# Cached key and value loads of the sample attention brought forward: new placement of the staging buffers in W, reordered query stage, and a later wait for the x1 stores

A Trainium2 kernel in raw Bass, reviewed for correctness before it was run.

## The reference

~~~python
import jax, jax.numpy as jnp
from jax import lax
import numpy as np
D_MODEL = 1024
BATCH = 1
SEQ = 2048
DEPTH = 1
DEC_BATCH = 8
DEC_SEQ = 16
PAST_LEN = 128
CHUNK = 64
D_CONV = 512
CONV_WIDTH = 31
D_SG = 512
SG_HEADS = 4
SG_HEAD_DIM = D_SG // SG_HEADS
SG_CHUNK = 128
D_MIX = D_CONV + D_SG
N_MEM = 256
X_HEADS = 4
X_HEAD_DIM = D_MODEL // X_HEADS
N_GROUPS = 4
EXPERTS_PER_GROUP = 8
N_EXPERTS = N_GROUPS * EXPERTS_PER_GROUP
TOP_K = 2
D_EXPERT = 512
MOE_BLOCK = 128
EPS = 1e-6
kernel_name = "hybrid_conv_sgmlp_memxattn_hmoe_stream_step"
def rms_norm(x, g):
    xf = x.astype(jnp.float32)
    y = xf * lax.rsqrt(jnp.mean(xf * xf, axis=-1, keepdims=True) + EPS)
    return (y * g.astype(jnp.float32)).astype(x.dtype)
def layer_norm(x, g, b):
    xf = x.astype(jnp.float32)
    mu = jnp.mean(xf, axis=-1, keepdims=True)
    var = jnp.mean(jnp.square(xf - mu), axis=-1, keepdims=True)
    y = (xf - mu) * lax.rsqrt(var + EPS) * g.astype(jnp.float32) + b.astype(jnp.float32)
    return y.astype(x.dtype)
def conformer_conv(a_in, a_gate, hist, conv_w, conv_b, ln_g, ln_b):
    a = a_in * jax.nn.sigmoid(a_gate)
    ext = jnp.concatenate([hist.astype(a.dtype), a], axis=1)
    y = lax.conv_general_dilated(
        ext, conv_w[:, None, :].astype(ext.dtype), window_strides=(1,), padding='VALID',
        dimension_numbers=('NWC', 'WIO', 'NWC'), feature_group_count=D_CONV)
    y = jax.nn.silu(layer_norm(y + conv_b.astype(y.dtype), ln_g, ln_b))
    return y, ext[:, -(CONV_WIDTH - 1):]
def spatial_gate(u, v, w_s, b_s):
    B, T, _ = v.shape
    L = min(T, SG_CHUNK)
    mask = jnp.tril(jnp.ones((L, L), dtype=bool))
    w = jnp.where(mask, w_s[:, :L, :L], 0).astype(v.dtype)
    vc = v.reshape(B, T // L, L, SG_HEADS, SG_HEAD_DIM)
    s = jnp.einsum('hij,bcjhd->bcihd', w, vc) + b_s[:, :L].T[:, :, None].astype(v.dtype)
    return u * s.reshape(B, T, D_SG)
def memory_kv(mem, g_mem, w_mk, w_mv):
    B = mem.shape[0]
    m = rms_norm(mem, g_mem)
    k = (m @ w_mk).reshape(B, N_MEM, X_HEADS, X_HEAD_DIM)
    v = (m @ w_mv).reshape(B, N_MEM, X_HEADS, X_HEAD_DIM)
    return k, v
def memory_attend(h, mem_k, mem_v, w_xq, w_xo):
    B, T, _ = h.shape
    q = (h @ w_xq).reshape(B, T, X_HEADS, X_HEAD_DIM)
    s = jnp.einsum('bqhd,bkhd->bhqk', q, mem_k.astype(q.dtype)).astype(jnp.float32) * (X_HEAD_DIM ** -0.5)
    p = jax.nn.softmax(s, axis=-1).astype(q.dtype)
    o = jnp.einsum('bhqk,bkhd->bqhd', p, mem_v.astype(q.dtype)).reshape(B, T, D_MODEL)
    return o @ w_xo
def routed_experts(t, expert, w_eg, w_eu, w_ed):
    n, D = t.shape
    a = n * TOP_K
    flat = expert.reshape(-1)
    order = jnp.argsort(flat)
    sorted_e = flat[order]
    counts = jnp.bincount(flat, length=N_EXPERTS)
    padded = (counts + MOE_BLOCK - 1) // MOE_BLOCK * MOE_BLOCK
    pad_end = jnp.cumsum(padded)
    pad_start = pad_end - padded
    start = jnp.cumsum(counts) - counts
    slot = pad_start[sorted_e] + jnp.arange(a, dtype=jnp.int32) - start[sorted_e]
    n_blocks = -(-a // MOE_BLOCK) + N_EXPERTS
    token_of_slot = jnp.full((n_blocks * MOE_BLOCK,), n, jnp.int32).at[slot].set((order // TOP_K).astype(jnp.int32))
    block_expert = jnp.minimum(
        jnp.searchsorted(pad_end, jnp.arange(n_blocks, dtype=jnp.int32) * MOE_BLOCK, side='right'), N_EXPERTS - 1)
    xs = jnp.concatenate([t, jnp.zeros((1, D), t.dtype)], axis=0)[token_of_slot].reshape(n_blocks, MOE_BLOCK, D)
    def expert_block(args):
        xb, e = args
        return (jax.nn.silu(xb @ w_eg[e]) * (xb @ w_eu[e])) @ w_ed[e]
    ys = lax.map(expert_block, (xs, block_expert)).reshape(-1, D)
    slot_of_assign = jnp.zeros((a,), jnp.int32).at[order].set(slot)
    return ys[slot_of_assign].reshape(n, TOP_K, D)
def hier_moe(h, w_rg, b_rg, w_re, b_re, w_eg, w_eu, w_ed):
    B, T, D = h.shape
    t = h.reshape(-1, D)
    lg = (t @ w_rg).astype(jnp.float32) + b_rg.astype(jnp.float32)
    p_g = jax.nn.softmax(lg, axis=-1)
    g_idx = jnp.argmax(lg, axis=-1)
    g_w = jnp.take_along_axis(p_g, g_idx[:, None], axis=1)
    le = jnp.einsum('nd,gde->nge', t, w_re).astype(jnp.float32) + b_re.astype(jnp.float32)
    le = jnp.take_along_axis(le, g_idx[:, None, None], axis=1)[:, 0]
    top_v, top_i = lax.top_k(le, TOP_K)
    gate = g_w * jax.nn.softmax(top_v, axis=-1)
    expert = (g_idx[:, None] * EXPERTS_PER_GROUP + top_i).astype(jnp.int32)
    y = routed_experts(t, expert, w_eg, w_eu, w_ed)
    return jnp.einsum('nk,nkd->nd', gate.astype(t.dtype), y).reshape(B, T, D)
def trunk_layer(x, conv_hist, mem_k, mem_v, g_mix, w_in, conv_w, conv_b, ln_conv_g, ln_conv_b, ln_v_g, ln_v_b,
                w_sg, b_sg, w_out, g_xattn, w_xq, w_xo, g_ffn, w_rg, b_rg, w_re, b_re, w_eg, w_eu, w_ed):
    h = rms_norm(x, g_mix)
    z = h @ w_in
    a_in, a_gate, u, v = jnp.split(z, [D_CONV, 2 * D_CONV, 2 * D_CONV + D_SG], axis=-1)
    a_out, new_hist = conformer_conv(a_in, a_gate, conv_hist, conv_w, conv_b, ln_conv_g, ln_conv_b)
    v = layer_norm(v, ln_v_g, ln_v_b)
    b_out = spatial_gate(u, v, w_sg, b_sg)
    x = x + jnp.concatenate([a_out, b_out], axis=-1) @ w_out
    x = x + memory_attend(rms_norm(x, g_xattn), mem_k, mem_v, w_xq, w_xo)
    x = x + hier_moe(rms_norm(x, g_ffn), w_rg, b_rg, w_re, b_re, w_eg, w_eu, w_ed)
    return x, new_hist, v
def setup_inputs(seed: int = 0) -> dict:
    key = jax.random.key(seed)
    ks = iter(jax.random.split(key, 40))
    def nrm(shape, scale):
        return jax.random.normal(next(ks), shape, jnp.float32) * scale
    def gain(shape):
        return 1.0 + nrm(shape, 0.02)
    return {
        "x_prompt": nrm((BATCH, SEQ, D_MODEL), 1.0),
        "x_sample": nrm((DEC_BATCH, DEC_SEQ, D_MODEL), 1.0),
        "mem_prompt": nrm((BATCH, N_MEM, D_MODEL), 1.0),
        "state_conv": nrm((DEPTH, DEC_BATCH, CONV_WIDTH - 1, D_CONV), 0.5),
        "cache_mem_k": nrm((DEPTH, DEC_BATCH, N_MEM, X_HEADS, X_HEAD_DIM), 1.0),
        "cache_mem_v": nrm((DEPTH, DEC_BATCH, N_MEM, X_HEADS, X_HEAD_DIM), 1.0),
        "g_mix": gain((DEPTH, D_MODEL)),
        "w_in": nrm((DEPTH, D_MODEL, 2 * D_CONV + 2 * D_SG), D_MODEL ** -0.5),
        "conv_w": nrm((DEPTH, CONV_WIDTH, D_CONV), CONV_WIDTH ** -0.5),
        "conv_b": nrm((DEPTH, D_CONV), 0.02),
        "ln_conv_g": gain((DEPTH, D_CONV)),
        "ln_conv_b": nrm((DEPTH, D_CONV), 0.02),
        "ln_v_g": gain((DEPTH, D_SG)),
        "ln_v_b": nrm((DEPTH, D_SG), 0.02),
        "w_sg": nrm((DEPTH, SG_HEADS, SG_CHUNK, SG_CHUNK), SG_CHUNK ** -0.5),
        "b_sg": 1.0 + nrm((DEPTH, SG_HEADS, SG_CHUNK), 0.1),
        "w_out": nrm((DEPTH, D_MIX, D_MODEL), D_MIX ** -0.5),
        "g_mem": gain((DEPTH, D_MODEL)),
        "w_mk": nrm((DEPTH, D_MODEL, D_MODEL), D_MODEL ** -0.5),
        "w_mv": nrm((DEPTH, D_MODEL, D_MODEL), D_MODEL ** -0.5),
        "g_xattn": gain((DEPTH, D_MODEL)),
        "w_xq": nrm((DEPTH, D_MODEL, D_MODEL), D_MODEL ** -0.5),
        "w_xo": nrm((DEPTH, D_MODEL, D_MODEL), D_MODEL ** -0.5),
        "g_ffn": gain((DEPTH, D_MODEL)),
        "w_router_group": nrm((DEPTH, D_MODEL, N_GROUPS), D_MODEL ** -0.5),
        "b_router_group": nrm((DEPTH, N_GROUPS), 0.01),
        "w_router_expert": nrm((DEPTH, N_GROUPS, D_MODEL, EXPERTS_PER_GROUP), D_MODEL ** -0.5),
        "b_router_expert": nrm((DEPTH, N_GROUPS, EXPERTS_PER_GROUP), 0.01),
        "w_expert_gate": nrm((DEPTH, N_EXPERTS, D_MODEL, D_EXPERT), D_MODEL ** -0.5),
        "w_expert_up": nrm((DEPTH, N_EXPERTS, D_MODEL, D_EXPERT), D_MODEL ** -0.5),
        "w_expert_down": nrm((DEPTH, N_EXPERTS, D_EXPERT, D_MODEL), D_EXPERT ** -0.5),
        "g_final": gain((D_MODEL,)),
    }
def reference(x_prompt, x_sample, mem_prompt, state_conv, cache_mem_k, cache_mem_v, g_mix, w_in, conv_w, conv_b,
              ln_conv_g, ln_conv_b, ln_v_g, ln_v_b, w_sg, b_sg, w_out, g_mem, w_mk, w_mv, g_xattn, w_xq, w_xo,
              g_ffn, w_router_group, b_router_group, w_router_expert, b_router_expert, w_expert_gate,
              w_expert_up, w_expert_down, g_final):
    xp = x_prompt
    xs = x_sample
    conv_p, conv_s, mk_p, mv_p, sgv_s = [], [], [], [], []
    for i in range(DEPTH):
        lw = (g_mix[i], w_in[i], conv_w[i], conv_b[i], ln_conv_g[i], ln_conv_b[i], ln_v_g[i], ln_v_b[i],
              w_sg[i], b_sg[i], w_out[i], g_xattn[i], w_xq[i], w_xo[i], g_ffn[i], w_router_group[i],
              b_router_group[i], w_router_expert[i], b_router_expert[i], w_expert_gate[i], w_expert_up[i],
              w_expert_down[i])
        k_p, v_p = memory_kv(mem_prompt, g_mem[i], w_mk[i], w_mv[i])
        hist0 = jnp.zeros((xp.shape[0], CONV_WIDTH - 1, D_CONV), xp.dtype)
        xp, hist_p, _ = trunk_layer(xp, hist0, k_p, v_p, *lw)
        xs, hist_s, v_s = trunk_layer(xs, state_conv[i], cache_mem_k[i], cache_mem_v[i], *lw)
        conv_p.append(hist_p)
        conv_s.append(hist_s)
        mk_p.append(k_p)
        mv_p.append(v_p)
        sgv_s.append(v_s)
    y_prompt = rms_norm(xp, g_final)
    y_sample = rms_norm(xs, g_final)
    new_state_conv_prompt = jnp.stack(conv_p)
    new_state_conv_sample = jnp.stack(conv_s)
    new_cache_mem_k_prompt = jnp.stack(mk_p)
    new_cache_mem_v_prompt = jnp.stack(mv_p)
    new_state_sg_v_sample = jnp.stack(sgv_s)
    return (y_prompt, y_sample, new_state_conv_prompt, new_state_conv_sample, new_cache_mem_k_prompt,
            new_cache_mem_v_prompt, new_state_sg_v_sample)
_drawn_inputs = setup_inputs
def setup_inputs(seed=0):
    import zlib
    import numpy as np
    out = dict(_drawn_inputs(seed))
    spreads = {}
    factors = {'conv_b': 2.861,
     'ln_conv_g': 3.999,
     'ln_conv_b': 2.869,
     'ln_v_g': 2.89,
     'ln_v_b': 2.861,
     'g_mem': 2.876,
     'g_xattn': 8.0,
     'g_ffn': 2.717,
     'b_router_group': 5.112,
     'b_router_expert': 5.61,
     'g_final': 2.9}
    for name, (base, spread) in spreads.items():
        noise = np.random.default_rng([zlib.crc32(name.encode()), seed]).standard_normal(out[name].shape)
        drawn = base * np.exp(spread * noise) if base else spread * noise
        out[name] = __import__('jax').numpy.asarray(drawn.astype(out[name].dtype))
    for name, factor in factors.items():
        out[name] = (out[name] * factor).astype(out[name].dtype)
    return out
~~~

## The kernel before

This version passed the check below.

Parts that the change does not touch are left out, as marked.

~~~python
from contextlib import ExitStack, contextmanager
import numpy as np
import concourse.bass as bass
from concourse import mybir
F32 = mybir.dt.float32
I32 = mybir.dt.int32
U32 = mybir.dt.uint32
ALU = mybir.AluOpType
ACT = mybir.ActivationFunctionType
X = mybir.AxisListType.X
P = 128
D = 1024
KD = D // P
NT = 17
PT = 16
SEQS, SLEN = 8, 16
DC = 512
CG = DC // P
TAPS = 31
HIST = TAPS - 1
HEADS, HD = 4, 256
NMEM = 256
SCALE = HD ** -0.5
NG, EPG, NE = 4, 8, 32
DE = 512
KE = DE // P
TOK = NT * P
PAIRS = 2 * TOK
CAP = TOK
LANES = 2
HALF = P // LANES
EPL = NE // LANES
REG = CAP + P
EARLY = 11
STEPS_MIN = PAIRS // P
STEPS_MAX = (PAIRS - EPL) // HALF + EPL + 1
EXPERT_COLS = 3 * 4096
SLOTS = 3
EPS = 1e-6
LOW = -3.0e38
# ... lines 41 to 63 left out
def build(nc, I, O):
# ... lines 65 to 80 left out
    with top:
        def alloc(stack):
            def sb(name, shape, dt=F32):
                return stack.enter_context(nc.sbuf_tensor(name, shape, dt))
            def pb(name, shape, dt=F32):
                return stack.enter_context(nc.psum_tensor(name, shape, dt))
            def sem(name):
                handle = stack.enter_context(nc.semaphore(name))
# ... lines 89 to 93 left out
        mixb_d = nc.dram_tensor("mixb_scratch", [NT, P, DC], F32, kind="Internal").ap()
        x1_d = nc.dram_tensor("x1_scratch", [NT, P, D], F32, kind="Internal").ap()
        x2_d = nc.dram_tensor("x2_scratch", [NT + 1, P, D], F32, kind="Internal").ap()
        h3_d = nc.dram_tensor("h3_scratch", [TOK + P, D], F32, kind="Internal").ap()
        table_d = nc.dram_tensor("table_scratch", [NE * REG, 2], F32, kind="Internal").ap()
        ident = sb("ident", [P, P])
        ones = sb("ones", [P, P])
        mhalf = sb("mhalf", [P, 1])
# ... lines 102 to 107 left out
        W = sb("W", [P, SLOTS * EXPERT_COLS])
        w_in = [W[:, 4096 * i:4096 * i + 4096].rearrange("p (k n) -> p k n", k=KD) for i in range(4)]
        w_out = W[:, 16384:24576].rearrange("p (k n) -> p k n", k=KD)
        w_xq = W[:, 0:8192].rearrange("p (k n) -> p k n", k=KD)
        w_xo = W[:, 8192:16384].rearrange("p (k n) -> p k n", k=KD)
        A = W[:, 16384:24576].rearrange("p (k n) -> p k n", k=KD)
        B = W[:, 24576:32768].rearrange("p (c n) -> p c n", c=8)
        w_mk = W[:, 0:8192].rearrange("p (k n) -> p k n", k=KD)
        w_mv = W[:, 8192:16384].rearrange("p (k n) -> p k n", k=KD)
        spare = [W[:, 32768 + D * i:32768 + D * i + D] for i in range(4)]
        settled = {nc.sync: sem("settled_sync"), nc.vector: sem("settled_vector"), nc.gpsimd: sem("settled_pool")}
        def settle(eng):
            eng.sem_inc(settled[eng], 1)
        win_here = [sem(f"win_here{i}") for i in range(4)]
        wmk_here = sem("wmk_here")
        wmv_here = sem("wmv_here")
        wout_here = sem("wout_here")
        wxq_here = sem("wxq_here")
        wxo_here = sem("wxo_here")
        wr_here = sem("wr_here")
        key_here = [sem(f"key_here{i}") for i in range(SEQS)]
        qT = W[:, 6144:7168].rearrange("p (c n) -> p c n", c=8)
        kv_stack = ExitStack()
        sbk, _, _ = alloc(kv_stack)
        KT = sbk("KT", [P, 8, NMEM])
        V = sbk("V", [P, 2, D])
        mix_stack = ExitStack()
        sbm, _, _ = alloc(mix_stack)
# ... lines 136 to 138 left out
        bsg_s = sbm("bsg_s", [P, HEADS])
        sext = sbm("sext", [P, CG, SEQS, HIST + SLEN])
        x_p = I["x_prompt"].rearrange("b (t p) d -> (b t) p d", p=P)
        x_s = I["x_sample"].rearrange("b t d -> (b t) d")
# ... lines 143 to 149 left out
        with one_stage() as st:
# ... lines 151 to 168 left out
            K = W[:, 32768:34816].rearrange("p (m d) -> p m d", m=2)
# ... lines 170 to 195 left out
            psg = pb("a_psg", [P, HEADS, P])
            psy = pb("a_psy", [P, CG, P])
            names = ("x_here0 v_consts squares eps rstd normed turned hT_done gate_psum val_psum v_psum u_psum tanh_done "
                     "sig_done a_done aT_psum stage_full conv_step y_ready vstat vagg veps vrstd vnmr vnormed "
                     "vgain v_done sg_psum u_done b_done bT_psum mb_done mb_out yT_psum ystat yagg yeps yrstd ynmr "
                     "ynormed ynT_psum ma_done state_out halo wo_psum wo_read x1_half "
                     "ident_set ident_done grow_here gcol_turned gcol_done mem_here mem_squares mem_eps mem_rstd mem_turned "
                     "memT_done small_here sg_here sgs_zero sg_masked sgw_turned sgT_done pcol_turned pcol_done hist_turned "
                     "hist_done hist_out table_set table_sent kv_psum kv_sbuf kv_out kt_psum kt_done").split()
            S = {n: sem("a_" + n) for n in names}
            mbl_here = [sem(f"a_mbl_here{i}") for i in range(2)]
            x1_in = [sem(f"a_x1_in{i}") for i in range(2)]
            x1_out = [sem(f"a_x1_out{i}") for i in range(2)]
            GATE, VAL, VV, UU = range(4)
            COL = [512, 0, 1536, 1024]
            def kt_bank(n):
                return (psg[:], pst[:], psz[2][:].rearrange("p (k m) -> p k m", k=4), psz[3][:].rearrange("p (k m) -> p k m", k=4))[n]
            with nc.Block() as block:
                @block.sync
                def _(sp):
                    def load(t):
                        need(sp, S["turned"], 2 * t.v)
                        settle(sp)
                        load_x(sp, x_in[0][:], t).then_inc(S["x_here0"], 16)
                    def store_b(t):
                        sp.wait_ge(S["mb_done"], t.v + 1)
                        sp.dma_start(row(mixb_d, t), mbT[:].rearrange("p c n -> p (c n)")).then_inc(S["mb_out"], 16)
                    def load_b(t):
# ... lines 224 to 227 left out
                        sp.dma_start(mbl[t.par].rearrange("p c n -> p (c n)"), row(mixb_d, t)).then_inc(mbl_here[t.par], 16)
                        need(sp, x1_out[t.par], 16 * t.half)
                        settle(sp)
                        load_x(sp, x1[t.par], t).then_inc(x1_in[t.par], 16)
                    def store_x1(t):
                        sp.wait_ge(S["x1_half"], 2 * t.v + 2)
                        settle(sp)
                        sp.dma_start(row(x1_d, t), x1[t.par]).then_inc(x1_out[t.par], 16)
                    def store_kv(n):
                        m, c = n % 4 // 2, 512 * (n % 2)
                        sp.wait_ge(S["kv_sbuf"], n + 1)
                        sp.dma_start(O["k" if n < 4 else "v"][P * m:P * m + P, c:c + 512],
                                     (K if n < 4 else V)[:, m, c:c + 512]).then_inc(S["kv_out"], 16)
                    def load_win(bank):
                        c = COL[bank]
# ... lines 243 to 272 left out
                    def step(s):
# ... lines 274 to 304 left out
                        if s.v == PT:
                            sp.wait_ge(S["a_done"], NT)
                            for q in range(SEQS):
                                sp.dma_start(O["state_s"][q, HIST - SLEN:HIST, :], a_tok[0][SLEN * q:SLEN * q + SLEN, :]).then_inc(S["state_out"], 16)
                        if s.v == NT:
# ... lines 310 to 314 left out
                            for n in range(4):
                                store_kv(n)
                        if s.v == NT + 3:
                            for n in range(4, 8):
                                store_kv(n)
                        if s.at(-4).exists():
                            store_x1(s.at(-4))
                    steps(sp, step, NT + 4, 0, NT + 4)
                    sp.wait_ge(S["state_out"], 16 * 10)
                    sp.wait_ge(S["hist_out"], 16)
                    sp.wait_ge(wr_here, 16 * (NG + 3))
                    sp.wait_ge(S["kv_out"], 128)
                    for i in range(2):
                        sp.wait_ge(x1_out[i], 16 * (9 - i))
                    sp.wait_ge(S["mb_out"], 16 * NT)
                @block.gpsimd
                def _(pool):
                    pool.memset(ident[:], 0.0).then_inc(S["ident_set"], 1)
                    pool.memset(mhalf[:], -0.5).then_inc(S["ident_set"], 1)
                    pool.memset(ones[:], 1.0).then_inc(S["ident_set"], 1)
                    pool.memset(total[:], 0.0).then_inc(S["ident_set"], 1)
                    pool.wait_ge(S["ident_set"], 4)
                    pool.affine_select(out=ident[:], in_=ident[:], compare_op=ALU.not_equal, fill=1.0, base=0,
                                       pattern=[[-1, P]], channel_multiplier=1).then_inc(S["ident_done"], 1)
                    def tables():
                        pool.memset(sgw_s, 0.0).then_inc(S["sgs_zero"], 1)
# ... lines 341 to 343 left out
                    def masks():
                        pool.wait_ge(S["sg_here"], 16 * (SEQS + 1))
                        for w in (sgw, sgw_s):
                            pool.affine_select(out=w, in_=w, compare_op=ALU.is_ge, fill=0.0, base=0,
# ... lines 348 to 636 left out
                def _(pe):
# ... lines 638 to 657 left out
                    pe.wait_ge(S["grow_here"], 48)
                    pe.transpose(psg[:, 0, 0:3 * KD], grow, ident[0:3 * KD, 0:3 * KD]).then_inc(S["gcol_turned"], 1)
                    def turn_mem(g):
                        m, half = g // 2, g % 2
# ... lines 662 to 682 left out
                    def turn_hist(a):
                        pe.wait_ge(S["hist_done" if a else "pcol_done"], 1)
                        for c in range(CG):
                            last = pe.transpose(psy[:, c, 0:120], hrow[:, a, P * c:P * c + P], ident[0:120, 0:120])
# ... lines 687 to 723 left out
                    def step(s):
# ... lines 725 to 781 left out
                        if s.exists():
# ... lines 783 to 786 left out
                            for c in range(CG):
                                last = pe.transpose(psx[:, c, :], a_tok[s.par][:, P * c:P * c + P], ident[:])
                            last.then_inc(S["aT_psum"], 1)
                        if isinstance(s.v, int) and s.v == 0:
# ... lines 791 to 798 left out
                        if t.exists():
# ... lines 800 to 802 left out
                            pe.wait_ge(mbl_here[t.par], 16 * (t.half + 1))
                            if s.exists():
                                pe.wait_ge(S["tanh_done"], s.v + 1)
                            for n in range(2):
                                need(pe, S["wo_read"], 2 * t.v - 1 + n)
                                for k in range(KD):
                                    last = pe.matmul(psz[n][:], (maT[:, k, :] if k < CG else mbl[t.par][:, k - CG, :]),
                                                     w_out[:, k, 512 * n:512 * n + 512], start=(k == 0), stop=(k == KD - 1))
                                last.then_inc(S["wo_psum"], 1)
                    steps(pe, step, NT + 4, 0, NT + 4)
        mix_stack.close()
        QW = 2 * SLEN
        raw = [W[:, c:c + 2 * D].rearrange("p (m d) -> p m d", m=2) for c in (32768, 34816, 0, 2048)]
        SEQ_ORDER = (0, 2, 4, 6, 1, 3, 5, 7)
        def load_cache(sp, cache, i, dst, signal):
            return sp.dma_start(dst, I[cache][0][SEQ_ORDER[i]].rearrange("(m p) h d -> p m (h d)", p=P)).then_inc(signal, 16)
        with one_stage() as st:
            sb, pb, sem = alloc(st)
            xs = sb("q_xs", [P, D])
            h2T = sb("q_h2T", [P, KD, P])
            VT = sb("q_VT", [P, 8, NMEM])
            wxqT = [sb(f"q_wxqT{i}", [P, D]) for i in range(4)]
            ss = sb("q_ss", [P, 1])
            rs = sb("q_rs", [P, 2])
            pst = [pb(f"q_pst{i}", [P, 8, P]) for i in range(2)]
            psm = [pb(f"q_psm{i}", [P, D]) for i in range(2)]
            names = "x_here squares eps rstd normed t_psum t_done m_psum m_done".split()
            S = {n: sem("q_" + n) for n in names}
            with nc.Block() as block:
                @block.sync
                def _(sp):
                    sp.dma_start(xs[:], x1_d[PT, :, :]).then_inc(S["x_here"], 16)
                    sp.dma_start(w_xo, I["w_xo"][0].rearrange(kview, p=P)).then_inc(wxo_here, 16)
                    for i in range(2):
                        load_cache(sp, "cache_mem_k", i, raw[i], key_here[i])
                    sp.wait_ge(S["x_here"], 16)
                @block.gpsimd
                def _(pool):
                    pool.wait_ge(S["squares"], 1)
                    settle(pool)
                    pool.tensor_scalar(rs[:, 0:1], ss[:], EPS, None, ALU.add).then_inc(S["eps"], 1)
                    pool.wait_ge(S["eps"], 1)
                    pool.tensor_tensor(rs[:, 1:2], rs[:, 0:1], mhalf[:], ALU.pow).then_inc(S["rstd"], 1)
                @block.scalar
                def _(act):
                    act.wait_ge(S["x_here"], 16)
                    act.activation(h2T[:].rearrange("p k n -> p (k n)"), xs[:], ACT.Square, scale=1 / 32, accum_out=ss[:]).then_inc(S["squares"], 1)
                    act.wait_ge(S["rstd"], 1)
                    act.wait_ge(S["squares"], 1)
# ... lines 852 to 864 left out
                def _(dve):
                    for m in range(2):
                        dve.wait_ge(S["t_psum"], m + 1)
                        dve.tensor_copy(VT[:, :, P * m:P * m + P], pst[m][:]).then_inc(S["t_done"], 1)
                    for c in range(8):
                        dve.wait_ge(S["t_psum"], c + 3)
                        if c >= 4:
                            dve.wait_ge(S["m_psum"], 2 * ((c - 4) // 2) + 2)
                        dve.tensor_copy(wxqT[c % 4][:], pst[c % 2][:].rearrange("p k n -> p (k n)")).then_inc(S["t_done"], 1)
                    dve.wait_ge(S["t_psum"], 11)
                    dve.tensor_tensor(h2T[:], pst[0][:], gcol[:, 8:16].unsqueeze(2).to_broadcast([P, KD, P]), ALU.mult).then_inc(S["t_done"], 1)
                    dve.wait_ge(S["t_psum"], 12)
                    dve.tensor_copy(qT[:], pst[1][:]).then_inc(S["t_done"], 1)
                @block.tensor
                def _(pe):
                    def turn_v(m):
                        for c in range(8):
                            last = pe.transpose(pst[m][:, c, :], V[:, m, P * c:P * c + P], ident[:])
                        last.then_inc(S["t_psum"], 1)
                    def turn_w(c):
                        pe.wait_ge(S["t_done"], c + 1)
                        for d in range(KD):
                            last = pe.transpose(pst[c % 2][:, d, :], w_xq[:, d, P * c:P * c + P], ident[:])
                        last.then_inc(S["t_psum"], 1)
                    def fold_b(j, c):
                        need(pe, S["m_done"], j - 1)
                        pe.wait_ge(S["t_done"], 2)
# ... lines 892 to 904 left out
                                                 start=(k == 0), stop=(k == 1))
                        last.then_inc(S["m_psum"], 1)
                    turn_v(0)
                    turn_v(1)
                    pe.wait_ge(wxq_here, 16)
                    turn_w(0)
                    turn_w(1)
                    for h in range(HEADS):
                        for i in range(2):
                            if 2 * h + 2 + i < 8:
                                turn_w(2 * h + 2 + i)
                            fold_a(2 * h + i, h, i)
                    pe.wait_ge(wxo_here, 16)
                    for c in range(8):
                        fold_b(8 + c, c)
                    pe.wait_ge(S["normed"], 1)
                    pe.wait_ge(S["t_done"], 9)
                    for k in range(KD):
                        last = pe.transpose(pst[0][:, k, :], xs[:, P * k:P * k + P], ident[:])
                    last.then_inc(S["t_psum"], 1)
                    pe.wait_ge(S["t_done"], 11)
                    for c in range(8):
                        for k in range(KD):
                            last = pe.matmul(pst[1][:, c, :], w_xq[:, k, P * c:P * c + P], h2T[:, k, :],
                                             start=(k == 0), stop=(k == KD - 1))
                    last.then_inc(S["t_psum"], 1)
        kv_stack.close()
        e_stack = ExitStack()
        sbe, _, seme = alloc(e_stack)
        gate_here = seme("gate_here")
        up_here = seme("up_here")
        down_here = seme("down_here")
        bidx = sbe("p_bidx", [P, 1])
        first_row = sbe("p_first_row", [P, LANES])
        last_row = sbe("p_last_row", [P, LANES])
        zero = sbe("p_zero", [P, EPL])
        prio = sbe("p_prio", [P, NE])
        load = sbe("p_load", [P, 4, NE])
        slot_base = sbe("p_slot_base", [1, EPL], I32)
        r_stack = ExitStack()
        sbr, _, _ = alloc(r_stack)
        x1n = [sbr(f"r_x1n{i}", [P, D]) for i in range(2)]
        h2T = [sbr(f"r_h2T{i}", [P, KD, P]) for i in range(2)]
        ORDER = [PT] + list(range(PT))
        with one_stage() as st:
            sb, pb, sem = alloc(st)
            KTs = [W[:, c:c + 2 * D].rearrange("p (k n) -> p k n", k=8) for c in (4096,)]
            KTs += [sb(f"s_KT{i}", [P, 8, NMEM]) for i in range(3)]
            late = [k[:].rearrange("p k n -> p (k n)").rearrange("p (m d) -> p m d", m=2) for k in KTs]
            only = sb("s_only", [P, SEQS, 8, QW])
            prob = sb("s_prob", [P, HEADS, NMEM])
            o_tok = sb("s_otok", [P, D])
            mx = sb("s_mx", [P, HEADS])
            nb = sb("s_nb", [P, HEADS])
            sm = sb("s_sm", [P, HEADS])
            rc = sb("s_rc", [P, HEADS])
            ss = sb("s_ss", [P, 1])
            rs = sb("s_rs", [P, 2])
            psa = pb("s_psa", [P, 8, P])
            psb = pb("s_psb", [P, 8, P])
            pss = pb("s_pss", [P, HEADS, NMEM])
            pso = pb("s_pso", [P, D])
            value_here = [sem(f"s_value_here{i}") for i in range(SEQS)]
            S = {n: sem("s_" + n) for n in ("zeroed q_only ka_psum kb_psum ka_done kb_done s_psum o_psum o_done oT_psum max_done nb_done "
                                            "exp_done rc_done prob_done pT_psum pT_done oT_done squares eps rstd normed h2_psum h2T_done").split()}
            x1n_here = [sem(f"s_x1n_here{i}") for i in range(2)]
            with nc.Block() as block:
                @block.sync
                def _(sp):
                    for i in range(2, SEQS):
                        need(sp, S["kb_psum"], i - 3)
                        load_cache(sp, "cache_mem_k", i, raw[i % 4], key_here[i])
                        if i == 3:
                            for j in (1, 2):
                                sp.dma_start(x1n[j % 2][:], x1_d[ORDER[j], :, :]).then_inc(x1n_here[j % 2], 16)
                    for i in range(4):
                        sp.wait_ge(S["kb_psum"], i + 5)
                        load_cache(sp, "cache_mem_v", i, raw[i], value_here[i])
                    sp.wait_ge(S["s_psum"], 2)
                    for i in range(4, SEQS):
                        load_cache(sp, "cache_mem_v", i, late[i % 4], value_here[i])
                    sp.wait_ge(x1n_here[0], 16)
                @block.gpsimd
                def _(pool):
                    pool.memset(only[:], 0.0).then_inc(S["zeroed"], 1)
                    pool.wait_ge(S["squares"], 1)
                    settle(pool)
                    pool.tensor_scalar(rs[:, 0:1], ss[:], EPS, None, ALU.add).then_inc(S["eps"], 1)
                    pool.wait_ge(S["eps"], 1)
                    pool.tensor_tensor(rs[:, 1:2], rs[:, 0:1], mhalf[:], ALU.pow).then_inc(S["rstd"], 1)
                def spread(copy, src, half, name):
                    tok = src.rearrange("p c (j u n) -> p j c u n", u=2, n=SLEN)
                    own = only[:].rearrange("p (j u) c n -> p j u c n", u=2)
                    chunks = slice(4 * half, 4 * half + 4)
# ... lines 999 to 1001 left out
                def _(act):
                    def copy(out, src):
                        return act.activation(out, src, ACT.Copy)
                    act.wait_ge(S["zeroed"], 1)
                    spread(copy, qT[:], 0, "q_only")
                    for i in range(SEQS):
                        act.wait_ge(S["ka_psum"], i + 1)
                        if i >= 4:
                            act.wait_ge(S["s_psum"], 1)
                        act.activation(KTs[i % 4][:, :, 0:P], psa[:], ACT.Copy).then_inc(S["ka_done"], 1)
                        if i == 3:
                            act.wait_ge(x1n_here[1], 16)
                            act.activation(o_tok[:], x1n[1][:], ACT.Square, scale=1 / 32, accum_out=ss[:]).then_inc(S["squares"], 1)
                        if i == 5:
                            act.wait_ge(S["rstd"], 1)
                            act.wait_ge(S["squares"], 1)
                            act.activation(x1n[1][:], x1n[1][:], ACT.Copy, scale=rs[:, 1:2]).then_inc(S["normed"], 1)
                    act.wait_ge(S["nb_done"], 1)
                    for h in range(HEADS):
# ... lines 1021 to 1027 left out
                    act.wait_ge(S["oT_psum"], 1)
                    act.activation(qT[:], psb[:], ACT.Copy).then_inc(S["oT_done"], 1)
                @block.vector
                def _(dve):
                    dve.wait_ge(S["zeroed"], 1)
                    spread(dve.tensor_copy, qT[:], 1, "q_only")
                    for i in range(SEQS):
                        dve.wait_ge(S["kb_psum"], i + 1)
                        if i >= 4:
                            dve.wait_ge(S["s_psum"], 1)
                        dve.tensor_copy(KTs[i % 4][:, :, P:2 * P], psb[:]).then_inc(S["kb_done"], 1)
                    dve.wait_ge(S["s_psum"], 2)
                    dve.tensor_reduce(mx[:], pss[:], X, ALU.max).then_inc(S["max_done"], 1)
                    dve.wait_ge(S["max_done"], 1)
# ... lines 1042 to 1047 left out
                    dve.wait_ge(S["rc_done"], 1)
                    dve.tensor_tensor(prob[:], prob[:], rc[:].unsqueeze(2).to_broadcast([P, HEADS, NMEM]), ALU.mult).then_inc(S["prob_done"], 1)
                    dve.wait_ge(S["pT_psum"], 1)
                    spread(dve.tensor_copy, psa[:], 1, "pT_done")
                    dve.wait_ge(S["o_psum"], 1)
                    dve.tensor_copy(o_tok[:, 512:1024], pso[:, 512:1024]).then_inc(S["o_done"], 1)
                @block.tensor
                def _(pe):
                    def turn_keys(i):
                        pe.wait_ge(key_here[i], 16)
                        need(pe, S["ka_done"], i)
                        for k in range(8):
                            last = pe.transpose(psa[:, k, :], raw[i % 4][:, 0, P * k:P * k + P], ident[:])
                        last.then_inc(S["ka_psum"], 1)
                        need(pe, S["kb_done"], i)
                        for k in range(8):
                            last = pe.transpose(psb[:, k, :], raw[i % 4][:, 1, P * k:P * k + P], ident[:])
                        last.then_inc(S["kb_psum"], 1)
                    def scores(u):
                        pe.wait_ge(S["ka_done"], 4 * u + 4)
                        pe.wait_ge(S["kb_done"], 4 * u + 4)
                        for h in range(HEADS):
                            for k in range(2):
                                for j in range(4):
                                    last = pe.matmul(pss[QW * j:QW * j + QW, h, :], only[:, 2 * j + u, 2 * h + k, :],
                                                     KTs[j][:, 2 * h + k, :], tile_position=(0, QW * j),
                                                     start=(u == 0 and h % 2 == 0 and k == 0), stop=(u == 1 and h % 2 == 1 and k == 1))
                        last.then_inc(S["s_psum"], 1)
                    def values(u):
                        for j in range(4):
                            pe.wait_ge(value_here[4 * u + j], 16)
                        for h in range(HEADS):
                            for m in range(2):
                                for j in range(4):
                                    src = late[j] if u else raw[j]
                                    last = pe.matmul(pso[QW * j:QW * j + QW, HD * h:HD * h + HD], only[:, 2 * j + u, 2 * h + m, :],
                                                     src[:, m, HD * h:HD * h + HD], tile_position=(0, QW * j),
                                                     start=(u == 0 and h % 2 == 0 and m == 0), stop=(u == 1 and h % 2 == 1 and m == 1))
                        return last
                    for i in range(4):
                        turn_keys(i)
                    pe.wait_ge(S["q_only"], 4)
                    scores(0)
                    for i in range(4, SEQS):
                        turn_keys(i)
                    scores(1)
                    pe.wait_ge(S["normed"], 1)
                    for k in range(KD):
                        last = pe.transpose(pso[:, P * k:P * k + P], x1n[1][:, P * k:P * k + P], ident[:])
                    last.then_inc(S["h2_psum"], 1)
                    pe.wait_ge(S["prob_done"], 1)
                    for h in range(HEADS):
                        for m in range(2):
                            last = pe.transpose(psa[:, 2 * h + m, :], prob[:, h, P * m:P * m + P], ident[:])
                    last.then_inc(S["pT_psum"], 1)
                    pe.wait_ge(S["pT_done"], 4)
# ... lines 1104 to 1107 left out
                    for c in range(8):
                        last = pe.transpose(psb[:, c, :], o_tok[:, P * c:P * c + P], ident[:])
                    last.then_inc(S["oT_psum"], 1)
        def load_part(eng, e, base, n, r):
            name, k, here = (("w_expert_gate", KD, gate_here), ("w_expert_up", KD, up_here), ("w_expert_down", KE, down_here))[n]
            need(eng, here, 16 * r)
            if not isinstance(r, int):
                settle(eng)
            dst = W[:, base + 4096 * n:base + 4096 * n + 4096] if isinstance(base, int) else W[:, bass.ds(base + 4096 * n, 4096)]
            eng.dma_start(dst.rearrange("p (k n) -> p k n", k=k),
                          I[name][0][bass.ds(e, 1), :, :].rearrange("a (k p) n -> p (a k) n", p=P)).then_inc(here, 16)
        with one_stage() as st:
# ... lines 1120 to 1172 left out
            NS = STEPS_MAX + 5
# ... lines 1174 to 1210 left out
            S = {n: sem("r_" + n) for n in names}
# ... lines 1212 to 1219 left out
            T = {n: sem("e_" + n) for n in e_names}
# ... lines 1221 to 1237 left out
            with nc.Block() as block:
                @block.sync
                def _(sp):
                    def load_n(i):
                        need(sp, S["normed"], i - 3)
                        sp.dma_start(x1n[i % 2][:], x1_d[ORDER[i], :, :]).then_inc(x1n_here[i % 2], 16)
                    def load_r(i):
                        need(sp, S["x2_done"], i - 1)
                        sp.dma_start(x1r[i % 2][:], x1_d[ORDER[i], :, :]).then_inc(x1r_here[i % 2], 16)
                    def store_x2(i):
                        sp.wait_ge(S["x2_done"], i + 1)
# ... lines 1249 to 1255 left out
                    for s in range(NT + 1):
# ... lines 1257 to 1266 left out
                        if s == NT - 1:
                            sp.wait_ge(S["s_psum"], NT - 1)
                            for n in range(3):
                                load_part(sp, 0, EXPERT_COLS, n, 1)
# ... lines 1271 to 1402 left out
                def _(act):
                    act.dma_start(gf[:], I["g_ffn"].partition_broadcast(P).rearrange("p a d -> p (a d)")).then_inc(S["consts"], 16)
                    def norm(i):
                        need(act, x1n_here[i % 2], 16 * ((i - 1) // 2))
                        need(act, S["h2_turned"], i - 2)
                        need(act, S["rstd1"], i - 2)
                        act.activation(xn, x1n[i % 2][:], ACT.Square, scale=1 / 32, accum_out=ss1[:]).then_inc(S["squares1"], 1)
                        act.wait_ge(S["rstd1"], i - 1)
                        act.wait_ge(S["squares1"], i - 1)
                        act.activation(xn, x1n[i % 2][:], ACT.Copy, scale=rs1[:, 1:2]).then_inc(S["normed"], 1)
                    def pT_out(i):
                        act.wait_ge(S["p_turned"], i)
# ... lines 1415 to 1478 left out
                    for m in range(2):
                        act.activation(hT[:, 2 * m:2 * m + 2, :], psh[0][:, 2 * m:2 * m + 2, :], ACT.Copy).then_inc(T["hT_hi" if m else "hT_lo"], 1)
                    act.wait_ge(x2_out[0], 16 * 9)
                    act.wait_ge(x2_out[1], 16 * 8)
                    act.wait_ge(S["h3_done"], NT)
                    y_evac(fixed(0))
                    act.wait_ge(S["s_psum"], NT - 1)
                    xT_out(fixed(1))
                    ns = count_steps(act)
# ... lines 1488 to 1494 left out
                def _(dve):
# ... lines 1496 to 1505 left out
                    def softmax(i):
                        dve.wait_ge(S["s_psum"], i)
                        need(dve, S["nb_done"], i - 1)
                        dve.tensor_reduce(mx[:], pss[:], X, ALU.max).then_inc(S["max_done"], 1)
# ... lines 1510 to 1630 left out
                    def xT_early():
                        dve.wait_ge(S["s_psum"], NT - 2)
                        dve.wait_ge(T["x_turned"], 2)
                        for m in range(2):
# ... lines 1635 to 1703 left out
                    tokens(fixed(2))
                    dve.wait_ge(S["s_psum"], NT - 1)
                    xT_out(fixed(1))
                    ns = count_steps(dve)
# ... lines 1708 to 1715 left out
                def _(pe):
# ... lines 1717 to 1725 left out
                    def scores(i, n):
# ... lines 1727 to 1732 left out
                        if n == 1:
                            last.then_inc(S["s_psum"], 1)
                    def turn_h2(i):
                        pe.wait_ge(S["normed"], i - 1)
# ... lines 1737 to 1797 left out
                    def work(t):
# ... lines 1799 to 1817 left out
                        for m in range(2):
                            pe.wait_ge(T["hT_hi" if m else "hT_lo"], t.v + 1)
                            for n in range(2):
                                for k in (2 * m, 2 * m + 1):
                                    last = both(psx[:, 512 * n:512 * n + 512], hT[:, k, :], base, 8192 + 1024 * k + 512 * n, k == 0, k == KE - 1)
                                if m:
                                    last.then_inc(T["down_done" if n else "y_half"], 1)
                    def product(out, k, at, stop):
                        pe.matmul(out[0:HALF, :], xT[0][:, k, 0:HALF], W[:, EXPERT_COLS + at:EXPERT_COLS + at + 512], start=(k == 0), stop=stop)
# ... lines 1827 to 1849 left out
                    def down_early():
# ... lines 1851 to 1854 left out
                        for n in range(2):
                            for k in range(KE):
# ... lines 1857 to 1859 left out
                                last = pe.matmul(out[HALF:P, :], hT[:, k, HALF:P], W[:, at:at + 512], start=(k == 0), stop=(k == KE - 1))
                            last.then_inc(T["down_done" if n else "y_half"], 1)
                    def turn_plan(m):
                        pe.wait_ge(T["listed"], 2 * m + 1)
# ... lines 1864 to 1929 left out
        with one_stage() as st:
# ... lines 1931 to 1937 left out
            S = {n: sem("f_" + n) for n in "gl_here squares eps rstd out_done out_sent".split()}
            acc_here = [sem(f"f_acc_here{t}") for t in range(NT)]
            y_p = O["y_p"].rearrange("b (t p) d -> (b t) p d", p=P)
            with nc.Block() as block:
                @block.sync
                def _(sp):
                    for t in range(NT):
                        sp.dma_start(acc[t], x2_d[1 + ORDER.index(t), :, :]).then_inc(acc_here[t], 16)
                    for t in range(0, NT, 2):
                        sp.wait_ge(S["out_done"], t + 1)
# ... lines 1948 to 1981 left out
_INS = ["x_prompt", "x_sample", "mem_prompt", "state_conv", "cache_mem_k", "cache_mem_v", "g_mix", "w_in", "conv_w", "conv_b",
# ... lines 1983 to 1985 left out
_OUTS = {"y_p": (1, 2048, D), "y_s": (SEQS, SLEN, D), "state_p": (HIST, DC), "state_s": (SEQS, HIST, DC),
         "k": (NMEM, D), "v": (NMEM, D), "sgv": (P, DC)}
def kernel(**inputs):
# ... lines 1989 to 1992 left out
    for name in _INS:
        a = np.ascontiguousarray(inputs[name])
        arrays[f"in_{name}"] = a
        I[name] = nc.dram_tensor(f"in_{name}", a.shape, mybir.dt.from_np(a.dtype), kind="ExternalInput").ap()
    for name, shape in _OUTS.items():
        O[name] = nc.dram_tensor(f"out_{name}", shape, F32, kind="ExternalOutput").ap()
# ... lines 1999 to 2004 left out
~~~

## The change

The change hides more of the cached key and value traffic behind compute. Six key slots replace four, keys 2 to 4 are loaded while the query stage still folds the value weights, and each value block gets its own place in W, so values no longer wait for the scores. The query projection moves ahead of the `fold_b` products so that the `w_xq` columns free up sooner. The x1 stores are waited for at the start of the query stage instead of at the end of the mixing stage.

~~~diff
--- before.py
+++ after.py
@@ -119,8 +119,9 @@
         def settle(eng):
             eng.sem_inc(settled[eng], 1)
         win_here = [sem(f"win_here{i}") for i in range(4)]
         wmk_here = sem("wmk_here")
+        x1_out = [sem(f"x1_out{i}") for i in range(2)]
         wmv_here = sem("wmv_here")
         wout_here = sem("wout_here")
         wxq_here = sem("wxq_here")
         wxo_here = sem("wxo_here")
@@ -204,9 +205,8 @@
                      "hist_done hist_out table_set table_sent kv_psum kv_sbuf kv_out kt_psum kt_done").split()
             S = {n: sem("a_" + n) for n in names}
             mbl_here = [sem(f"a_mbl_here{i}") for i in range(2)]
             x1_in = [sem(f"a_x1_in{i}") for i in range(2)]
-            x1_out = [sem(f"a_x1_out{i}") for i in range(2)]
             GATE, VAL, VV, UU = range(4)
             COL = [512, 0, 1536, 1024]
             def kt_bank(n):
                 return (psg[:], pst[:], psz[2][:].rearrange("p (k m) -> p k m", k=4), psz[3][:].rearrange("p (k m) -> p k m", k=4))[n]
@@ -323,10 +323,8 @@
                     sp.wait_ge(S["state_out"], 16 * 10)
                     sp.wait_ge(S["hist_out"], 16)
                     sp.wait_ge(wr_here, 16 * (NG + 3))
                     sp.wait_ge(S["kv_out"], 128)
-                    for i in range(2):
-                        sp.wait_ge(x1_out[i], 16 * (9 - i))
                     sp.wait_ge(S["mb_out"], 16 * NT)
                 @block.gpsimd
                 def _(pool):
                     pool.memset(ident[:], 0.0).then_inc(S["ident_set"], 1)
@@ -811,9 +809,9 @@
                                 last.then_inc(S["wo_psum"], 1)
                     steps(pe, step, NT + 4, 0, NT + 4)
         mix_stack.close()
         QW = 2 * SLEN
-        raw = [W[:, c:c + 2 * D].rearrange("p (m d) -> p m d", m=2) for c in (32768, 34816, 0, 2048)]
+        raw = [W[:, c:c + 2 * D].rearrange("p (m d) -> p m d", m=2) for c in (32768, 34816, 0, 2048, 4096, 7168)]
         SEQ_ORDER = (0, 2, 4, 6, 1, 3, 5, 7)
         def load_cache(sp, cache, i, dst, signal):
             return sp.dma_start(dst, I[cache][0][SEQ_ORDER[i]].rearrange("(m p) h d -> p m (h d)", p=P)).then_inc(signal, 16)
         with one_stage() as st:
@@ -830,13 +828,18 @@
             S = {n: sem("q_" + n) for n in names}
             with nc.Block() as block:
                 @block.sync
                 def _(sp):
+                    for i in range(2):
+                        sp.wait_ge(x1_out[i], 16 * (9 - i))
                     sp.dma_start(xs[:], x1_d[PT, :, :]).then_inc(S["x_here"], 16)
                     sp.dma_start(w_xo, I["w_xo"][0].rearrange(kview, p=P)).then_inc(wxo_here, 16)
                     for i in range(2):
                         load_cache(sp, "cache_mem_k", i, raw[i], key_here[i])
                     sp.wait_ge(S["x_here"], 16)
+                    sp.wait_ge(S["t_psum"], 12)
+                    for i in range(2, 5):
+                        load_cache(sp, "cache_mem_k", i, raw[i], key_here[i])
                 @block.gpsimd
                 def _(pool):
                     pool.wait_ge(S["squares"], 1)
                     settle(pool)
@@ -913,11 +916,8 @@
                         for i in range(2):
                             if 2 * h + 2 + i < 8:
                                 turn_w(2 * h + 2 + i)
                             fold_a(2 * h + i, h, i)
-                    pe.wait_ge(wxo_here, 16)
-                    for c in range(8):
-                        fold_b(8 + c, c)
                     pe.wait_ge(S["normed"], 1)
                     pe.wait_ge(S["t_done"], 9)
                     for k in range(KD):
                         last = pe.transpose(pst[0][:, k, :], xs[:, P * k:P * k + P], ident[:])
@@ -927,8 +927,11 @@
                         for k in range(KD):
                             last = pe.matmul(pst[1][:, c, :], w_xq[:, k, P * c:P * c + P], h2T[:, k, :],
                                              start=(k == 0), stop=(k == KD - 1))
                     last.then_inc(S["t_psum"], 1)
+                    pe.wait_ge(wxo_here, 16)
+                    for c in range(8):
+                        fold_b(8 + c, c)
         kv_stack.close()
         e_stack = ExitStack()
         sbe, _, seme = alloc(e_stack)
         gate_here = seme("gate_here")
@@ -947,11 +950,11 @@
         h2T = [sbr(f"r_h2T{i}", [P, KD, P]) for i in range(2)]
         ORDER = [PT] + list(range(PT))
         with one_stage() as st:
             sb, pb, sem = alloc(st)
-            KTs = [W[:, c:c + 2 * D].rearrange("p (k n) -> p k n", k=8) for c in (4096,)]
+            KTs = [W[:, c:c + 2 * D].rearrange("p (k n) -> p k n", k=8) for c in (9216,)]
             KTs += [sb(f"s_KT{i}", [P, 8, NMEM]) for i in range(3)]
-            late = [k[:].rearrange("p k n -> p (k n)").rearrange("p (m d) -> p m d", m=2) for k in KTs]
+            vals = [W[:, c:c + 2 * D].rearrange("p (m d) -> p m d", m=2) for c in (11264, 13312)] + [raw[i] for i in (2, 3, 4, 5, 0, 1)]
             only = sb("s_only", [P, SEQS, 8, QW])
             prob = sb("s_prob", [P, HEADS, NMEM])
             o_tok = sb("s_otok", [P, D])
             mx = sb("s_mx", [P, HEADS])
@@ -970,20 +973,18 @@
             x1n_here = [sem(f"s_x1n_here{i}") for i in range(2)]
             with nc.Block() as block:
                 @block.sync
                 def _(sp):
-                    for i in range(2, SEQS):
-                        need(sp, S["kb_psum"], i - 3)
-                        load_cache(sp, "cache_mem_k", i, raw[i % 4], key_here[i])
-                        if i == 3:
-                            for j in (1, 2):
-                                sp.dma_start(x1n[j % 2][:], x1_d[ORDER[j], :, :]).then_inc(x1n_here[j % 2], 16)
-                    for i in range(4):
-                        sp.wait_ge(S["kb_psum"], i + 5)
-                        load_cache(sp, "cache_mem_v", i, raw[i], value_here[i])
-                    sp.wait_ge(S["s_psum"], 2)
-                    for i in range(4, SEQS):
-                        load_cache(sp, "cache_mem_v", i, late[i % 4], value_here[i])
+                    load_cache(sp, "cache_mem_k", 5, raw[5], key_here[5])
+                    for i in (6, 7):
+                        sp.wait_ge(S["kb_psum"], i - 5)
+                        load_cache(sp, "cache_mem_k", i, raw[i - 6], key_here[i])
+                    for j in (1, 2):
+                        sp.dma_start(x1n[j % 2][:], x1_d[ORDER[j], :, :]).then_inc(x1n_here[j % 2], 16)
+                    for i in range(SEQS):
+                        if i >= 2:
+                            sp.wait_ge(S["kb_psum"], i + 1)
+                        load_cache(sp, "cache_mem_v", i, vals[i], value_here[i])
                     sp.wait_ge(x1n_here[0], 16)
                 @block.gpsimd
                 def _(pool):
                     pool.memset(only[:], 0.0).then_inc(S["zeroed"], 1)
@@ -1056,13 +1057,13 @@
                     def turn_keys(i):
                         pe.wait_ge(key_here[i], 16)
                         need(pe, S["ka_done"], i)
                         for k in range(8):
-                            last = pe.transpose(psa[:, k, :], raw[i % 4][:, 0, P * k:P * k + P], ident[:])
+                            last = pe.transpose(psa[:, k, :], raw[i % 6][:, 0, P * k:P * k + P], ident[:])
                         last.then_inc(S["ka_psum"], 1)
                         need(pe, S["kb_done"], i)
                         for k in range(8):
-                            last = pe.transpose(psb[:, k, :], raw[i % 4][:, 1, P * k:P * k + P], ident[:])
+                            last = pe.transpose(psb[:, k, :], raw[i % 6][:, 1, P * k:P * k + P], ident[:])
                         last.then_inc(S["kb_psum"], 1)
                     def scores(u):
                         pe.wait_ge(S["ka_done"], 4 * u + 4)
                         pe.wait_ge(S["kb_done"], 4 * u + 4)
@@ -1078,9 +1079,9 @@
                             pe.wait_ge(value_here[4 * u + j], 16)
                         for h in range(HEADS):
                             for m in range(2):
                                 for j in range(4):
-                                    src = late[j] if u else raw[j]
+                                    src = vals[4 * u + j]
                                     last = pe.matmul(pso[QW * j:QW * j + QW, HD * h:HD * h + HD], only[:, 2 * j + u, 2 * h + m, :],
                                                      src[:, m, HD * h:HD * h + HD], tile_position=(0, QW * j),
                                                      start=(u == 0 and h % 2 == 0 and m == 0), stop=(u == 1 and h % 2 == 1 and m == 1))
                         return last
~~~

## The check

The check is the build for the chip, then a run in the instruction-level simulator with its race detector on. The run must end, and the outputs must be finite and agree with the reference within bounds. The ways it can end:

A. it passes
B. a data race: two accesses to the same memory (SBUF, PSUM or DRAM) that nothing orders, a PSUM bank conflict among them
C. a semaphore race: a wait that different increments can meet, or an increment or clear that is not ordered with a wait and can change what the wait sees
D. deadlock or hang: instructions wait on each other for ever, whether the build finds the cycle, the simulator stops, or the run times out
E. NaN or inf turns up in an output or on the way
F. wrong values: finite, but they differ from the reference by more than the check allows
G. a read of memory that was never written or still holds another tile's data, or an access out of bounds
H. the build refuses the kernel: no space, an operand or instruction that the hardware rules do not allow, or a check of the builder such as low-precision accumulation
I. the chip stops the program with an error

## The review, before the run

**W map in the sample stages.** The key slots `raw` are at 32768, 34816, 0, 2048, 4096 and 7168, each 2048 columns wide. `qT` is 6144:7168, `KTs[0]` is now 9216:11264, and the first two `vals` are 11264:13312 and 13312:15360. These ranges are disjoint from each other and from `A` (16384:24576) and `B` (24576:32768). Against the weight views, `w_xq` is 0:8192 and `w_xo` is 8192:16384.

**Early key loads.** Keys 2 to 4 overwrite 0:6144 after `sp.wait_ge(S["t_psum"], 12)`. The count is two for `turn_v`, eight for `turn_w`, one for the h2 transposes and one for the query product. That product is the last reader of `w_xq`, so the order holds. The visible lines show no `w_xq` read in `fold_b`, which follows.

**Moved `fold_b`.** PE now waits for `normed` before the folds 8 to 15. ACT goes from `x_here` and `squares` to the `rstd` wait, with the normalising copy evidently next, so it needs no `fold_b` result. DVE waits only for `m_psum` up to 4, which `fold_a` supplies. No cycle is seen.

**Key and value slots in the score stage.**
- Keys 6 and 7 go to `raw[0]` and `raw[1]` after `kb_psum` 1 and 2, and PE reads them through `raw[i % 6]`.
- Values 2 to 7 wait for `kb_psum` 3 to 8, which retires the key in exactly the slot they take; `vals[6]` waits for 7 and `vals[7]` for 8.
- `values(u)` waits for `value_here[4 * u + j]` and reads `vals[4 * u + j]`, the same sequence as before.
- The x1n loads follow `kb_psum` 2, and ACT needs them only after its fourth key copy. There is no deadlock.

**x1 stores.** `x1_out` is now outside the stage, and 16 * 9 and 16 * 8 match nine even and eight odd tiles. Sync waits before reading `x1_d` and before loading `raw[0:2]`. `x1[t.par]` is used without `[:]`, so it is probably a slice of W, perhaps of `spare`. If it were a stage allocation instead, DVE's write of `VT` could race with a store still in flight. This is a secondary doubt.

**Lifetime of `w_xo`: the place that deserves the least trust.** `fold_b` only builds `B` from the prompt's values. The sample tile attends to its own cached values, giving `o_tok`, and still needs `o @ w_xo`.

In the score stage PE ends with the transposes of `o_tok` and `oT_psum`. ACT then saves the result with `act.activation(qT[:], psb[:], ACT.Copy)`. No output projection follows in that stage. It must therefore happen in the next stage, for `ORDER[0] = PT`, from `qT` and `w_xo`.

The old layout agrees. It kept keys, `KTs[0]` and `qT` inside 0:7168 and 32768:36864 and reused the `KTs` as `late`, leaving 8192:16384 alone throughout.

The new layout writes there:
- key 5, and later value 5, cover 8192:9216, which is chunk 0;
- `KTs[0]` covers 9216:11264, chunks 1 and 2;
- `vals[0]` and `vals[1]` cover 11264:15360, chunks 3 to 6.

Seven of the eight 1024-column chunks of `w_xo` are lost. The diff adds no reload of it. The next stage would multiply by cached keys and values of scale about 1 instead of weights of scale about 1/32.

These writes are ordered with the old reads and with the later ones by semaphores and stage boundaries, so the race detector has nothing to report. The data is written and finite, so neither NaN nor an uninitialised read results. `y_sample` would be far off, while prompt attention through `A` and `B` is untouched. Only a reload of `w_xo` in omitted lines would save it, and the old version had no need of one.

**Space.** Two semaphores become persistent, SBUF allocation sizes do not change, and every slice ends at or below 36864.

Chances: A 7%, B 6%, C 1%, D 2%, E 1%, F 80%, G 1%, H 1%, I 1%.

Forecast: F

## The result

The version gave wrong values.

~~~text
output 0 (1, 2048, 1024): relative error 6.634e-06 (under 2e-2 is asked for); farthest at (0, 443, 148): 3.5120837688446045 for 3.512568950653076
output 1 (8, 16, 1024): relative error 1.368e+00 (under 2e-2 is asked for); farthest at (7, 8, 36): 7.789188861846924 for -10.187809944152832
output 2 (1, 1, 30, 512): relative error 5.159e-07 (under 2e-2 is asked for); farthest at (0, 0, 5, 177): -1.5044602155685425 for -1.504462718963623
output 3 (1, 8, 30, 512): relative error 3.923e-07 (under 2e-2 is asked for); farthest at (0, 0, 29, 110): -2.141273021697998 for -2.141275644302368
output 4 (1, 1, 256, 4, 256): relative error 4.920e-07 (under 2e-2 is asked for); farthest at (0, 0, 105, 0, 29): -4.4217448234558105 for -4.421759128570557
output 5 (1, 1, 256, 4, 256): relative error 4.938e-07 (under 2e-2 is asked for); farthest at (0, 0, 151, 3, 214): 4.09933614730835 for 4.099349021911621
output 6 (1, 8, 16, 512): relative error 4.456e-07 (under 2e-2 is asked for); farthest at (0, 7, 3, 247): 3.529386043548584 for 3.529376268386841
~~~

## Why

**The fault.** Three new placements put sample-attention data on top of `w_xo`, which is still needed. The view is `w_xo = W[:, 8192:16384]`, eight chunks of 1024 columns. `fold_b` uses it for the prompt. The sample tile needs it again, after its attention, for the product that the reference writes as `o @ w_xo`.

That product is not in the query stage, since the sample's scores do not exist yet. It is not in the score stage either: PE there ends with the transposes of `o_tok`, and ACT saves them with `act.activation(qT[:], psb[:], ACT.Copy)`. So it belongs to a later stage. The printed lines do not show it.

**What overwrites the weights.** In the score stage:
- `raw[5]` at 7168:9216 holds key 5 and later value 5. Its second half, 8192:9216, is chunk 0.
- `KTs[0]`, moved by `for c in (9216,)`, covers 9216:11264, which is chunks 1 and 2. It last holds turned key 4.
- `vals[0]` and `vals[1]`, from `for c in (11264, 13312)`, cover 11264:15360, which is chunks 3 to 6.

Only chunk 7, 15360:16384, survives. The old layout put nothing of the score stage in 8192:16384: its keys were at 32768:36864 and 0:4096, `KTs[0]` at 4096:6144, and `late` reused the `KTs`.

**How the message follows.** The sample tile is projected with cached keys and values of scale about 1 in place of weights of scale 1/32. The result is finite, and the x2, the routing and the experts of that tile inherit it. Output 1, the sample output, fails at 1.368e+00. Output 0, the prompt output, agrees to 6.634e-06, because prompt attention goes through `A` and `B`, which were built in the query stage, `B` from the still intact `w_xo`. Outputs 2 to 6 do not depend on this projection and agree.

The race detector had nothing to report here: semaphores and stage boundaries order the writes. The order itself leaves the wrong data in place.

**What is not the cause.** Output 0 shows that moving `fold_b` after the query product left `A` and `B` good, and that the prompt's x1 tiles arrived whole after the `x1_out` waits moved. Keys 2 to 4 go to 0:6144 after `sp.wait_ge(S["t_psum"], 12)`, when PE has finished with `w_xq`. The counts for values 2 to 7 match the slots they take. These last two points are read from the code, and no race was reported against them; the output that failed cannot confirm them.

**Repair (not run; none is shown).** Keep 8192:16384 free until the sample projection has read it. The change the evidence supports most directly is to restore the old four-slot `raw`, the old `KTs` and `late`, and the score-stage and query-stage loads and PE reads that go with them. The `x1_out` and `fold_b` moves need not be undone for this fault.

Shifting the new slots elsewhere in `W` is not enough. Besides `qT`, `w_xo`, `A`, `B` and the four old key slots, only 4096:6144 and 7168:8192 remain, 3072 columns. The new map needs `raw[4]`, `raw[5]`, `KTs[0]` and two value slots, 10240 columns. Another way is to load `w_xo` again after `values` and the score stage have finished with the area, with a wait before the projection. That costs a 4 MiB load.

**What is not settled.** The projection's own lines are left out, so its read of `w_xo` is inferred from the reference and the old layout. No run with a repair excludes a second fault on the sample path.

## On a chip

The chip would do the same harm: the DMA and copy destinations in the code overlap `w_xo`, so the sample output would be finite and wrong, probably without an error. This rests on the code's column ranges and the simulator's values; no chip run is shown.

## The review in hindsight

The forecast was right, and the deciding step was to ask who still needed `w_xo` after `fold_b`. The review noted that `B` is built from the prompt's values only, that the sample tile "still needs `o @ w_xo`", and that the score stage ends with no output projection. It then checked the new ranges against 8192:16384 and counted seven of eight chunks lost.

It also used the old layout as evidence, since that kept the range clear throughout. Its prediction that `y_sample` would be far off while the prompt stays untouched is what the seven outputs show.

The secondary doubt, a race through `x1[t.par]` if that were a stage allocation, did not show: the run reached the comparison and the prompt output agreed.

## What to carry to other kernels

When staging buffers move inside a shared arena, compare each new range with every view that is still live, including views whose next reader is in a later stage. A range that the old layout carefully avoided may be a sign of such a reader. Properly ordered overwrites raise no race, so do not rely on the race detector to find them: trace the last use of the old contents, and compare values. When one output fails and the others agree to 1e-5 or better, look for what that output alone reads.
